# A change to a kernel

A Trainium2 kernel in Tile for eight cores. Each change is traced through the code before it is run; then its result is given, and at the end why.

## The inputs

From the reference program:

~~~python
D_MODEL = 1024
BATCH = 1
SEQ = 1024
DEPTH = 2
GRID_W = 64
RET_HEADS = 4
RET_DK = 128
RET_DV = 128
RET_CHUNK = 128
NA_HEADS = 8
NA_DH = 64
NA_KH = 8
NA_KW = 16
GQA_HEADS = 8
GQA_KV_HEADS = 2
GQA_DH = 64
Q_BLOCK = 128
ROPE_THETA = 10000.0
RMS_EPS = 1e-6
LN_EPS = 1e-5
RET_W = RET_HEADS * RET_DV
NA_W = NA_HEADS * NA_DH
GQA_W = GQA_HEADS * GQA_DH
GQA_KV_W = GQA_KV_HEADS * GQA_DH
IN_SEGMENTS = (
    ("ret_q", RET_HEADS * RET_DK, False),
    ("ret_k", RET_HEADS * RET_DK, False),
    ("ret_v", RET_W, True),
    ("ret_z", RET_W, False),
    ("na_q", NA_W, False),
    ("na_k", NA_W, False),
    ("na_v", NA_W, True),
    ("na_z", NA_W, False),
    ("gqa_q", GQA_W, False),
    ("gqa_k", GQA_KV_W, False),
    ("gqa_v", GQA_KV_W, True),
    ("gqa_z", GQA_W, False),
    ("gate_a", D_MODEL, False),
    ("gate_b", D_MODEL, False),
    ("gate_c", D_MODEL, False),
)
D_IN = sum(s for _, s, _ in IN_SEGMENTS)
~~~

The reference program's inputs, by name, type and shape, before any split over the cores:

~~~text
x: bfloat16 [1, 1024, 1024]
w_in: bfloat16 [2, 1024, 8448]
ret_theta_fwd: bfloat16 [2, 4]
ret_theta_bwd: bfloat16 [2, 4]
ret_gn_gain: bfloat16 [2, 512]
na_rpb: bfloat16 [2, 8, 15, 31]
gqa_q_norm: bfloat16 [2, 64]
gqa_k_norm: bfloat16 [2, 64]
w_branch_a: bfloat16 [2, 512, 1024]
w_branch_b: bfloat16 [2, 512, 1024]
w_branch_c: bfloat16 [2, 512, 1024]
w_out: bfloat16 [2, 1024, 1024]
ln_gain: bfloat16 [2, 1024]
ln_bias: bfloat16 [2, 1024]
~~~

## The kernel

This version passes the check below.

~~~python
import contextlib
import math
import numpy as np
import concourse.bass as bass
from concourse import mybir
from concourse.masks import make_identity
from concourse.kernels.custom_comms.mesh import tile_mesh_allgather_device, tile_mesh_alltoall_device
BF = mybir.dt.bfloat16
F16 = mybir.dt.float16
F32 = mybir.dt.float32
I32 = mybir.dt.int32
ALU = mybir.AluOpType
ACTF = mybir.ActivationFunctionType
X = mybir.AxisListType.X
G8 = [list(range(8))]
ALL = ("core_a", "core_b", "hbm")
DEPTH = 2
L = 1024
D = 1024
ALPHA = (2.0 * DEPTH) ** 0.25
NEG = -1.0e30
SCR = 128.0 ** -0.5
SEG = {}
_o = 0
for _n, _s in (("rq", 512), ("rk", 512), ("rv", 512), ("rz", 512), ("nq", 512), ("nk", 512), ("nv", 512),
               ("nz", 512), ("cq", 512), ("ck", 128), ("cv", 128), ("cz", 512), ("ga", 1024), ("gb", 1024), ("gc", 1024)):
    SEG[_n] = _o
    _o += _s
KB0 = [0, 0, 0, 1, 2, 3, 4, 4]
NKB = [4, 4, 5, 5, 5, 5, 4, 4]
QI = [[i for i in range(8) if KB0[i] <= kb < KB0[i] + NKB[i]] for kb in range(8)]
POFF = [sum(len(QI[j]) for j in range(kb)) for kb in range(9)]
def input_shard_spec():
    return {
        "x": (None, ALL, None),
        "na_rpb": (None, ALL, None, None),
        "ret_theta_fwd": (None, ("core_a", "core_b")),
        "ret_theta_bwd": (None, ("core_a", "core_b")),
        "ret_gn_gain": (None, ("core_a", "core_b")),
    }
def _tables():
    t = np.arange(L, dtype=np.float32)
    inv = 1.0 / (10000.0 ** np.linspace(0.0, 1.0, 64, dtype=np.float32))
    ang = t[:, None] * inv[None, :]
    c, s = np.cos(ang), np.sin(ang)
    lay = lambda a: np.ascontiguousarray(a.reshape(-1, 128, a.shape[-1]).transpose(1, 0, 2)).astype(np.float32)
    half = np.zeros((2, 128, 1040), np.float32)
    for h in range(2):
        half[h, :, 0:256] = lay(c[512 * h:512 * h + 512]).reshape(128, 256)
        half[h, :, 256:512] = lay(s[512 * h:512 * h + 512]).reshape(128, 256)
        tl = np.arange(512, dtype=np.float32)
        dq = 512 - tl if h == 0 else tl + 1
        dk = 511 - tl if h == 0 else tl
        half[h, :, 528:1040] = dq[None, :]
        half[h, :, 512:516] = dk.reshape(4, 128).T
        half[h, :, 516] = h
        half[h, :, 517] = 1 - h
    n = 16
    iax = 10000.0 ** (-np.arange(n, dtype=np.float32) / n)
    row, col = np.floor(t / 64), t % 64
    a = np.concatenate([row[:, None] * iax, col[:, None] * iax], -1)
    ac, as_ = np.cos(a), np.sin(a)
    g = lay(np.concatenate([ac, ac, -as_, as_], -1))
    gk = np.zeros((8, 128, 2, 128), np.float32)
    for p in range(8):
        b = 4 * (p % 2) + 2 * ((p // 2) % 2)
        gk[p] = g[:, b:b + 2]
    q = np.arange(64)
    cs = np.clip(q - 8, 0, 48)
    k = np.arange(64)
    ok = (k[None] >= cs[:, None]) & (k[None] < cs[:, None] + 16)
    cm = np.where(ok, 0.0, NEG).astype(np.float32)
    cm = np.concatenate([cm, cm], 0)
    return half, g, gk, cm
def kernel(tc, ins, outs):
    nc = tc.nc
    pid = nc.partition_id()
    half_np, g_np, gk_np, cm_np = _tables()
    half_d = nc.inline_tensor(half_np, "t_half")
    g_d = nc.inline_tensor(g_np, "t_g")
    gk_d = nc.inline_tensor(gk_np, "t_gk")
    cm_d = nc.inline_tensor(cm_np, "t_cm")
    scr = nc.dram_tensor("rpb_scr", [15, DEPTH, 64, 160], BF)
    w_in = ins["w_in"]
    rh = pid // 2
    kvh = pid // 4
    half = pid % 2
    mate = (pid // 2) * 2 + 1 - pid % 2
    qoff = ((pid // 2) % 2) * 2
    with contextlib.ExitStack() as es:
        P1 = es.enter_context(tc.sbuf_pool(name="const", bufs=1))
        PW = es.enter_context(tc.sbuf_pool(name="wts", bufs=1))
        PA = es.enter_context(tc.sbuf_pool(name="act", bufs=1))
        P2 = es.enter_context(tc.sbuf_pool(name="work", bufs=2))
        PSB = es.enter_context(tc.psum_pool(name="psb", bufs=2))
        PSM = es.enter_context(tc.psum_pool(name="psm", bufs=2))
        PSA = es.enter_context(tc.psum_pool(name="psa", bufs=2))
        def big():
            return PSB.tile([128, 1024], F32, tag="big", name="big")
        def mm():
            return PSM.tile([128, 512], F32, tag="mm", name="mm")
        def acc(shape, dt=F32):
            return PSA.tile(shape, dt, tag="acc", name="acc")
        xrow = PA.tile([128, D], BF, name="xrow", tag="xnb")
        nc.sync.dma_start(out=xrow[:], in_=ins["x"][0])
        ident = P1.tile([128, 128], BF, name="ident")
        make_identity(nc, ident[:])
        def load_w1(l):
            wr = w_in[l].rearrange("(k p) c -> p k c", p=128)
            wn = PW.tile([128, 8, 128], BF, tag="wn", name="wn")
            wret = PW.tile([128, 8, 512], BF, tag="wret", name="wret")
            wkv = PW.tile([128, 8, 128], BF, tag="wkv", name="wkv")
            ws = PW.tile([128, 8, 256], BF, tag="ws", name="ws")
            def ld(dst, off, n, idx):
                nc.sync.dma_start(out=dst, in_=wr[:, :, bass.ds(idx * n + off, n)])
            ld(wn[:, :, 0:64], SEG["nq"], 64, pid)
            ld(wn[:, :, 64:128], SEG["nk"], 64, pid)
            for j, n in enumerate(("rq", "rk", "rv", "rz")):
                ld(wret[:, :, 128 * j:128 * j + 128], SEG[n], 128, rh)
            ld(wkv[:, :, 0:64], SEG["ck"], 64, kvh)
            ld(wkv[:, :, 64:128], SEG["cv"], 64, kvh)
            for j, n in enumerate(("cq", "nv", "nz", "cz")):
                ld(ws[:, :, 64 * j:64 * j + 64], SEG[n], 64, pid)
            return wn, wret, wkv, ws
        def load_w2(l):
            wr = w_in[l].rearrange("(k p) c -> p k c", p=128)
            wg = PW.tile([128, 8, 3, 128], BF, tag="wg", name="wg")
            for j in range(3):
                nc.sync.dma_start(out=wg[:, :, j, :], in_=wr[:, :, bass.ds(pid * 128 + SEG["ga"] + 1024 * j, 128)])
            wxa = PW.tile([128, 4, 128], BF, tag="wxa", name="wxa")
            nc.sync.dma_start(out=wxa[:], in_=ins["w_branch_a"][l].rearrange("(h d) c -> d h c", d=128)[:, :, bass.ds(pid * 128, 128)])
            wx = [wxa]
            for n in ("w_branch_b", "w_branch_c"):
                t = PW.tile([128, 8, 128], BF, tag="wx" + n[-1], name="wx")
                for a in range(2):
                    nc.sync.dma_start(out=t[64 * a:64 * a + 64], in_=ins[n][l].rearrange("(h d) c -> d h c", d=64)[:, :, bass.ds(pid * 128, 128)])
                wx.append(t)
            return wg, wx
        def load_wo(l):
            wo = PA.tile([128, 8, 1024], BF, tag="xa", name="wo")
            for q in range(2):
                nc.sync.dma_start(out=wo[:, 4 * q:4 * q + 4, :], in_=ins["w_out"][l][q * 512:q * 512 + 512, :].rearrange("(k p) c -> p k c", p=128))
            return wo
        def rsqrt(v, n, tag):
            y = P2.tile([128, n], F32, tag=tag + "y", name="y")
            t = P2.tile([128, n], F32, tag=tag + "t", name="t")
            nc.vector.tensor_scalar(out=y[:].bitcast(I32), in0=v.bitcast(I32), scalar1=-0.5, scalar2=1597463007.0, op0=ALU.mult, op1=ALU.add)
            for _ in range(3):
                nc.vector.tensor_tensor(out=t[:], in0=y[:], in1=y[:], op=ALU.mult)
                nc.vector.scalar_tensor_tensor(out=t[:], in0=t[:], scalar=-0.5, in1=v, op0=ALU.mult, op1=ALU.mult)
                nc.vector.scalar_tensor_tensor(out=y[:], in0=t[:], scalar=1.5, in1=y[:], op0=ALU.add, op1=ALU.mult)
            return y
        def bc(ap, shape):
            return ap.to_broadcast(shape)
        def gather_x(src, gb):
            pt = acc([128, 8, 128], BF)
            for k in range(8):
                nc.tensor.transpose(pt[:, k, :], src[:, k * 128:(k + 1) * 128], ident[:])
            xo = PA.tile([128, 2, 4, 128], BF, tag="xo", name="xo")
            if gb is None:
                for h in range(2):
                    nc.vector.tensor_copy(xo[:, h], pt[:, 4 * h:4 * h + 4])
            else:
                for k in range(8):
                    o = xo[:, k // 4, k % 4, :]
                    if k % 2:
                        nc.scalar.activation(o, pt[:, k, :], ACTF.Identity, bias=gb[1][:, k:k + 1], scale=gb[0][:, k:k + 1])
                    else:
                        nc.vector.tensor_scalar(out=o, in0=pt[:, k, :], scalar1=gb[0][:, k:k + 1], scalar2=gb[1][:, k:k + 1], op0=ALU.mult, op1=ALU.add)
            xa = PA.tile([128, 2, 8, 4, 128], BF, tag="xa", name="xa")
            xav = [xa[:, h].rearrange("p r k c -> p r (k c)") for h in range(2)]
            with tc.collective(replica_groups=G8, shared_outs=xav, sems=2) as cc:
                incs = []
                for h in range(2):
                    incs.append(cc.remote_dma_broadcast_einops(xav[h], xo[:, h].rearrange("p k c -> p (k c)"), remote_sem=cc.sems[h], repeat="R p f -> S p R f"))
                for h in range(2):
                    cc.wait_inc(cc.sems[h], incs[h], acquire=[xav[h]])
            return xa
        xa = gather_x(xrow, None)
        W1 = load_w1(0)
        pad = P1.tile([15, DEPTH, 160], BF, name="pad")
        nc.vector.memset(pad[:], 0.0)
        nc.sync.dma_start(out=pad[:, :, 48:79], in_=ins["na_rpb"][:, 0].rearrange("l r c -> r l c"))
        htab = P1.tile([128, 528], F32, name="htab")
        nc.sync.dma_start(out=htab[:], in_=half_d[bass.ds(half, 1)].rearrange("o p c -> (o p) c")[:, 0:528])
        stg = PA.tile([128, 3, 896], F32, tag="pTn", name="stg")
        dq = PA.tile([128, 512], F32, tag="yb", name="dq")
        nc.sync.dma_start(out=dq[:], in_=half_d[bass.ds(half, 1)].rearrange("o p c -> (o p) c")[:, 528:1040])
        th = P1.tile([128, 2, DEPTH], BF, name="th")
        for j, n in enumerate(("ret_theta_fwd", "ret_theta_bwd")):
            nc.sync.dma_start(out=th[:, j, :], in_=ins[n].rearrange("l o -> (o l)").partition_broadcast(128))
        cmt = P1.tile([128, 64], F32, name="cmt")
        nc.sync.dma_start(out=cmt[:], in_=cm_d[:])
        for l in range(DEPTH):
            nc.sync.dma_start(out=scr[:, l], in_=pad[:, l, :].unsqueeze(1).to_broadcast([15, 64, 160]))
        qkg = P1.tile([128, DEPTH, 2, 64], BF, name="qkg")
        for j, n in enumerate(("gqa_q_norm", "gqa_k_norm")):
            nc.sync.dma_start(out=qkg[:, :, j, :], in_=ins[n][:, :].flatten().partition_broadcast(128).rearrange("p (l c) -> p l c", l=DEPTH))
        gkt = P1.tile([128, 2, 128], F32, name="gkt")
        nc.sync.dma_start(out=gkt[:], in_=gk_d[bass.ds(pid, 1)].rearrange("o p r c -> (o p) r c"))
        gnb = P1.tile([128, DEPTH, 128], BF, name="gnb")
        nc.sync.dma_start(out=gnb[:], in_=ins["ret_gn_gain"][:, :].flatten().partition_broadcast(128).rearrange("p (l c) -> p l c", l=DEPTH))
        tts = []
        for l in range(DEPTH):
            tt = P1.tile([128, 16, 64], BF, name="tt", tag=f"tt{l}")
            nc.vector.memset(tt[:], 0.0)
            for a in range(2):
                s_ = bass.AP(scr, 64 * 160 * l + 63, [[159, 64], [160 * 64 * DEPTH, 15], [1, 64]])
                nc.sync.dma_start(out=tt[64 * a:64 * a + 64, a:a + 15, :], in_=s_)
            tts.append(tt)
        W2 = load_w2(0)
        lgT = P1.tile([128, 2, 8], BF, name="lgT")
        nc.sync.dma_start(out=lgT[:, 0], in_=ins["ln_gain"][0].rearrange("(k p) -> p k", p=128), allow_slow_non_contiguous=True)
        nc.sync.dma_start(out=lgT[:, 1], in_=ins["ln_bias"][0].rearrange("(k p) -> p k", p=128), allow_slow_non_contiguous=True)
        def load_ln(l):
            t = P1.tile([128, 2, D], BF, name="lgb", tag="lgb")
            nc.sync.dma_start(out=t[:, 0, :], in_=ins["ln_gain"][l].partition_broadcast(128))
            nc.sync.dma_start(out=t[:, 1, :], in_=ins["ln_bias"][l].partition_broadcast(128))
            return t
        lgT32 = P1.tile([128, 2, 8], F32, name="lgT32")
        nc.gpsimd.tensor_copy(lgT32[:], lgT[:])
        hc = htab[:, 516:517]
        nh = htab[:, 517:518]
        th32 = P1.tile([128, 2, DEPTH], F32, name="th32")
        nc.vector.tensor_copy(th32[:], th[:])
        tabs = P1.tile([128, 2, DEPTH], F32, name="tabs")
        nc.vector.tensor_scalar(out=tabs[:], in0=th32[:], scalar1=-1.0, scalar2=None, op0=ALU.mult)
        nc.vector.tensor_tensor(out=tabs[:], in0=tabs[:], in1=th32[:], op=ALU.min)
        nc.scalar.activation(tabs[:], tabs[:], ACTF.Exp)
        nc.scalar.activation(tabs[:], tabs[:], ACTF.Ln, bias=1.0)
        lw = P1.tile([128, 2, DEPTH], F32, name="lw")
        nc.vector.tensor_scalar(out=lw[:], in0=th32[:], scalar1=0.0, scalar2=None, op0=ALU.min)
        nc.vector.tensor_tensor(out=lw[:], in0=lw[:], in1=tabs[:], op=ALU.subtract)
        lwn = P1.tile([128, 2, DEPTH], F32, name="lwn")
        nc.vector.tensor_scalar(out=lwn[:], in0=lw[:], scalar1=-1.0, scalar2=None, op0=ALU.mult)
        lk = P1.tile([128, DEPTH], F32, name="lk")
        lq = P1.tile([128, DEPTH], F32, name="lq")
        nc.vector.tensor_scalar(out=lk[:], in0=lw[:, 1], scalar1=hc, scalar2=None, op0=ALU.mult)
        nc.vector.scalar_tensor_tensor(out=lk[:], in0=lw[:, 0], scalar=nh, in1=lk[:], op0=ALU.mult, op1=ALU.add)
        nc.vector.tensor_scalar(out=lq[:], in0=lw[:, 0], scalar1=hc, scalar2=None, op0=ALU.mult)
        nc.vector.scalar_tensor_tensor(out=lq[:], in0=lw[:, 1], scalar=nh, in1=lq[:], op0=ALU.mult, op1=ALU.add)
        dif = stg[:, 2, :]
        nc.gpsimd.iota(dif, pattern=[[1, 896]], base=-384, channel_multiplier=-1, allow_small_or_imprecise_dtypes=True)
        cosr = htab[:, 0:256].rearrange("p (r c) -> p r c", r=4)
        sinr = htab[:, 256:512].rearrange("p (r c) -> p r c", r=4)
        def ret_tables(l):
            st = P2.tile([128, 896], BF, name="strip", tag="strip")
            e = stg
            nc.vector.tensor_scalar(out=e[:, 0], in0=dif, scalar1=0.0, scalar2=lw[:, 0, l:l + 1], op0=ALU.max, op1=ALU.mult)
            nc.vector.tensor_scalar(out=e[:, 1], in0=dif, scalar1=0.0, scalar2=lwn[:, 1, l:l + 1], op0=ALU.min, op1=ALU.mult)
            nc.vector.scalar_tensor_tensor(out=e[:, 0], in0=e[:, 0], scalar=math.log(SCR), in1=e[:, 1], op0=ALU.add, op1=ALU.add)
            nc.scalar.activation(st[:], e[:, 0], ACTF.Exp)
            wq = P2.tile([128, 512], BF, name="wq", tag="wq")
            nc.vector.tensor_scalar(out=e[:, 1, 0:512], in0=dq[:], scalar1=lq[:, l:l + 1], scalar2=math.log(SCR), op0=ALU.mult, op1=ALU.add)
            nc.scalar.activation(wq[:], e[:, 1, 0:512], ACTF.Exp)
            wk = P2.tile([128, 4], F32, name="wk", tag="wk")
            nc.scalar.activation(wk[:], htab[:, 512:516], ACTF.Exp, scale=lk[:, l:l + 1])
            gnh = P2.tile([128, 128], F32, name="gnh", tag="gnh")
            nc.vector.tensor_scalar(out=gnh[:], in0=gnb[:, l, :], scalar1=0.5, scalar2=None, op0=ALU.mult)
            return st, wq, wk, gnh
        RT = [ret_tables(l) for l in range(DEPTH)]
        def na_tables(l):
            tm = tts[l]
            nc.gpsimd.tensor_tensor(out=tm[:], in0=tts[l][:], in1=bc(cmt[:].unsqueeze(1), [128, 16, 64]), op=ALU.add)
            bi = P2.tile([128, 10, 64], BF, name="bi", tag="bi")
            nc.vector.tensor_copy(bi[:], tm[:, 3:13, :])
            nc.vector.memset(bi[64:128, 0, :], NEG)
            nc.vector.memset(bi[0:64, 8, :], NEG)
            nc.vector.memset(bi[:, 9, :], NEG)
            return tm, bi
        def gqa_tables(l):
            g32 = P1.tile([128, 2, 2, 64], F32, name="g32", tag="g32")
            nc.vector.tensor_scalar(out=g32[:, 0, 0, :], in0=qkg[:, l, 0, :], scalar1=0.125, scalar2=None, op0=ALU.mult)
            nc.vector.tensor_copy(g32[:, 1, 0, :], qkg[:, l, 1, :])
            nc.vector.tensor_copy(g32[:, :, 1, 0:32], g32[:, :, 0, 32:64])
            nc.vector.tensor_copy(g32[:, :, 1, 32:64], g32[:, :, 0, 0:32])
            gk = P2.tile([128, 2, 128], F32, name="gk", tag="gk")
            nc.gpsimd.tensor_tensor(out=gk[:], in0=gkt[:], in1=bc(g32[:, 1].rearrange("p t c -> p (t c)").unsqueeze(1), [128, 2, 128]), op=ALU.mult)
            gq = PA.tile([128, 8, 128], F32, name="gq", tag="gq")
            nc.sync.dma_start(out=gq[:], in_=g_d[:])
            nc.gpsimd.tensor_tensor(out=gq[:], in0=gq[:], in1=bc(g32[:, 0].rearrange("p t c -> p (t c)").unsqueeze(1), [128, 8, 128]), op=ALU.mult)
            return gq, gk
        vt = PA.tile([128, 2, 8, 66], BF, name="vt")
        nc.vector.memset(vt[:, :, :, 64:66], 2.0)
        qTn = PA.tile([65, L], BF, name="qTn")
        kTn = PA.tile([65, L], BF, name="kTn")
        qTg = PA.tile([65, L], BF, name="qTg")
        kTg = PA.tile([65, L], BF, name="kTg")
        nc.vector.memset(kTn[64:65, :], 1.0)
        nc.vector.memset(kTg[64:65, :], 1.0)
        ax = PA.tile([128, D], F32, tag="ax", name="ax")
        nc.gpsimd.tensor_scalar(out=ax[:], in0=xrow[:], scalar1=ALPHA, scalar2=None, op0=ALU.mult)
        def qk_norm_rope(dst, rawv, table, n):
            sq = P2.tile([128, n, 64], F32, tag=f"sq{n}", name="sq", bufs=1)
            nc.scalar.activation(sq[:], rawv, ACTF.Square)
            ss = P2.tile([128, n], F32, tag=f"ss{n}", name="ss")
            nc.vector.tensor_reduce(out=ss[:], in_=sq[:], axis=X, op=ALU.add)
            nc.vector.tensor_scalar(out=ss[:], in0=ss[:], scalar1=1.0 / 64.0, scalar2=1e-6, op0=ALU.mult, op1=ALU.add)
            t2 = P2.tile([128, n, 64], F32, tag=f"sq{n}", name="t2", bufs=1)
            nc.gpsimd.tensor_tensor(out=t2[:, :, 0:32], in0=rawv[:, :, 32:64], in1=table[:, :, 64:96], op=ALU.mult)
            nc.gpsimd.tensor_tensor(out=t2[:, :, 32:64], in0=rawv[:, :, 0:32], in1=table[:, :, 96:128], op=ALU.mult)
            t1 = P2.tile([128, n, 64], F32, tag=f"t1{n}", name="t1", bufs=1)
            nc.vector.tensor_tensor(out=t1[:], in0=rawv, in1=table[:, :, 0:64], op=ALU.mult)
            nc.vector.tensor_tensor(out=t1[:], in0=t1[:], in1=t2[:], op=ALU.add)
            rs_ = rsqrt(ss[:], n, f"rg{n}")
            nc.vector.tensor_tensor(out=dst, in0=t1[:], in1=bc(rs_[:].unsqueeze(2), [128, n, 64]), op=ALU.mult)
        def send_o(src_rows, n, tag):
            pt = acc([128, n, 128], BF)
            for j in range(n):
                nc.tensor.transpose(pt[:, j, :], src_rows[:, 128 * j:128 * j + 128], ident[:])
            oT = P2.tile([128, n, 128], BF, tag="oT" + tag, name="oT", bufs=1)
            nc.scalar.copy(oT[:], pt[:])
            og = PA.tile([128, 8, n * 128], BF, tag={"a": "oga", "b": "sraw", "c0": "kva", "c1": "gq"}[tag], name="og")
            tile_mesh_allgather_device(tc, og[:], oT[:].rearrange("p j c -> p (j c)"), "R p f -> S p R f", replica_groups=G8)
            return og
        for l in range(DEPTH):
            wn, wret, wkv, ws = W1
            wg, wx = W2
            def xl(r, k):
                return xa[:, k // 4, r, k % 4, :]
            def xr(h, k):
                return xa[:, k // 4, 4 * h:4 * h + 4, k % 4, :]
            xh = PA.tile([128, 2, 4, 512], BF, tag="xh", name="xh")
            xav = xa[:].rearrange("p h r k c -> p h r (k c)")
            nc.vector.memset(qTn[64:65, :], 0.0)
            nc.vector.memset(qTg[64:65, :], 0.0)
            for q in range(2):
                nc.vector.tensor_copy(xh[:, q], xav[:, q, bass.ds(half * 4, 4), :])
            xq = PA.tile([128, 2, 2, 512], BF, tag="sT", name="xq")
            for q in range(2):
                nc.vector.tensor_copy(xq[:, q], xh[:, q, bass.ds(qoff, 2), :])
            for hh in range(2):
                pn = mm()
                for k in range(8):
                    nc.tensor.matmul(pn[:], lhsT=wn[:, k, :], rhs=xr(hh, k), start=(k == 0), stop=(k == 7))
                nc.scalar.mul(qTn[0:64, hh * 512:hh * 512 + 512], pn[0:64, :], 0.125)
                nc.vector.tensor_copy(kTn[0:64, hh * 512:hh * 512 + 512], pn[64:128, :])
            strip, wq, wk, gnh = RT[l]
            raw = PA.tile([128, 4, 512], F32, tag="raw", name="raw")
            rqk = PA.tile([128, 4, 2, 128], BF, tag="rqk", name="rqk")
            vr = PA.tile([128, 4, 128], BF, tag="vr", name="vr")
            kw = PA.tile([128, 4, 128], BF, tag="kw", name="kw")
            for r in range(4):
                pb = mm()
                for k in range(8):
                    nc.tensor.matmul(pb[:], lhsT=xh[:, k // 4, r, 128 * (k % 4):128 * (k % 4) + 128], rhs=wret[:, k, :], start=(k == 0), stop=(k == 7))
                nc.scalar.copy(raw[:, r, :], pb[:])
            for h in range(2):
                rr = slice(2 * h, 2 * h + 2)
                s4 = raw[:, rr, 0:256].rearrange("p r (s t c) -> p r s t c", s=2, t=2)
                t1 = P2.tile([128, 2, 2, 2, 64], F32, tag="rt1", name="rt1")
                t2 = P2.tile([128, 2, 2, 2, 64], F32, tag="rt2", name="rt2")
                for r in range(2):
                    cb = bc(cosr[:, 2 * h + r].unsqueeze(1), [128, 4, 64])
                    sb_ = bc(sinr[:, 2 * h + r].unsqueeze(1), [128, 2, 64])
                    nc.vector.tensor_tensor(out=t1[:, r].rearrange("p s t c -> p (s t) c"), in0=s4[:, r].rearrange("p s t c -> p (s t) c"), in1=cb, op=ALU.mult)
                    nc.gpsimd.tensor_tensor(out=t2[:, r, :, 0, :], in0=s4[:, r, :, 1, :], in1=sb_, op=ALU.mult)
                    nc.gpsimd.tensor_tensor(out=t2[:, r, :, 1, :], in0=s4[:, r, :, 0, :], in1=sb_, op=ALU.mult)
                d4 = rqk[:, rr].rearrange("p r s (t c) -> p (r s) t c", t=2)
                t1v = t1[:].rearrange("p r s t c -> p (r s) t c")
                t2v = t2[:].rearrange("p r s t c -> p (r s) t c")
                nc.vector.tensor_tensor(out=d4[:, :, 0, :], in0=t1v[:, :, 0, :], in1=t2v[:, :, 0, :], op=ALU.subtract)
                nc.vector.tensor_tensor(out=d4[:, :, 1, :], in0=t1v[:, :, 1, :], in1=t2v[:, :, 1, :], op=ALU.add)
            nc.scalar.copy(vr[:], raw[:, :, 256:384])
            nc.vector.tensor_tensor(out=kw[:], in0=rqk[:, :, 1, :], in1=bc(wk[:].unsqueeze(2), [128, 4, 128]), op=ALU.mult)
            GQ, GK = gqa_tables(l)
            kvx = PA.tile([128, 384], BF, tag="kvx", name="kvx")
            pk = acc([128, 2, 128])
            for r in range(2):
                for k in range(8):
                    nc.tensor.matmul(pk[:, r, :], lhsT=xq[:, k // 4, r, 128 * (k % 4):128 * (k % 4) + 128], rhs=wkv[:, k, :], start=(k == 0), stop=(k == 7))
            kraw = P2.tile([128, 2, 128], F32, tag="kraw", name="kraw", bufs=1)
            nc.scalar.copy(kraw[:], pk[:])
            nc.gpsimd.tensor_copy(kvx[:, 256:384].rearrange("p (r c) -> p r c", r=2), kraw[:, :, 64:128])
            qk_norm_rope(kvx[:, 128:256].rearrange("p (r c) -> p r c", r=2), kraw[:, :, 0:64], GK, 2)
            pS = acc([128, 128])
            for r in range(4):
                nc.tensor.matmul(pS[:], lhsT=kw[:, r, :], rhs=vr[:, r, :], start=(r == 0), stop=(r == 3))
            nc.scalar.copy(kvx[:, 0:128], pS[:])
            kva = PA.tile([128, 8, 384], BF, tag="kva", name="kva")
            tile_mesh_allgather_device(tc, kva[:], kvx[:], "R p f -> S p R f", replica_groups=G8)
            TM, BI = na_tables(l)
            nm = P2.tile([128, 8], BF, tag="nm", name="nm")
            for i in range(8):
                ps = big()
                n = NKB[i] * 128
                k0 = KB0[i] * 128
                bt = BI[:].rearrange("p m c -> p (m c)") if 2 <= i <= 5 else TM[:, 2 * (KB0[i] - i) + 7:2 * (KB0[i] - i) + 7 + 2 * NKB[i], :].rearrange("p m c -> p (m c)")
                for c0 in range(0, n, 512):
                    c1 = min(n, c0 + 512)
                    nc.tensor.matmul(ps[:, c0:c1], lhsT=qTn[:, i * 128:i * 128 + 128], rhs=kTn[:, k0 + c0:k0 + c1], start=True, stop=False)
                    nc.tensor.matmul(ps[:, c0:c1], lhsT=ident[:], rhs=bt[:, c0:c1], start=False, stop=True)
                nc.vector.tensor_reduce(out=nm[:, i:i + 1], in_=ps[:, 0:n], axis=X, op=ALU.max, negate=True)
            kTr = PA.tile([128, 4, 128], BF, tag="kTr", name="kTr")
            qTr = PA.tile([128, 4, 128], BF, tag="qTr", name="qTr")
            qTw = PA.tile([128, 512], BF, tag="qTw", name="qTw")
            for s, dst in ((1, kTr), (0, qTr)):
                pt = acc([128, 4, 128], BF)
                for r in range(4):
                    nc.tensor.transpose(pt[:, r, :], rqk[:, r, s, :], ident[:])
                nc.scalar.copy(dst[:], pt[:])
            nc.vector.tensor_tensor(out=qTw[:], in0=qTr[:].rearrange("p r c -> p (r c)"), in1=wq[:], op=ALU.mult)
            sraw = PA.tile([128, 8, 256], F32, tag="sraw", name="sraw")
            sz = PA.tile([128, 8, 128], BF, tag="sz", name="sz")
            for r2 in range(4):
                pa = mm()
                pav = pa[:].rearrange("p (r c) -> p r c", r=2)
                for j in range(2):
                    for k in range(8):
                        nc.tensor.matmul(pav[:, j, :], lhsT=xl(2 * r2 + j, k), rhs=ws[:, k, :], start=(k == 0), stop=(k == 7))
                nc.scalar.copy(sraw[:, 2 * r2:2 * r2 + 2, :], pav)
            nc.gpsimd.tensor_copy(vt[:, 0, :, 0:64], sraw[:, :, 64:128])
            for h in range(2):
                hs = slice(4 * h, 4 * h + 4)
                tz = P2.tile([128, 4, 128], F32, tag="tz", name="tz", bufs=1)
                nc.scalar.activation(tz[:], sraw[:, hs, 128:256], ACTF.Tanh, scale=0.5)
                nc.vector.scalar_tensor_tensor(out=sz[:, hs, :], in0=tz[:], scalar=1.0, in1=sraw[:, hs, 128:256], op0=ALU.add, op1=ALU.mult)
            szr = PA.tile([128, 4, 128], F32, tag="szr", name="szr")
            nc.scalar.activation(szr[:], raw[:, :, 384:512], ACTF.Tanh, scale=0.5)
            nc.vector.scalar_tensor_tensor(out=szr[:], in0=szr[:], scalar=1.0, in1=raw[:, :, 384:512], op0=ALU.add, op1=ALU.mult)
            nc.gpsimd.tensor_tensor(out=szr[:], in0=szr[:], in1=bc(gnh[:].unsqueeze(1), [128, 4, 128]), op=ALU.mult)
            sT = PA.tile([128, 4, 512], BF, tag="sT", name="sT")
            for kb in range(4):
                ps = mm()
                nc.tensor.matmul(ps[:], lhsT=kTr[:, kb, :], rhs=qTr[:].rearrange("p r c -> p (r c)"), start=True, stop=True)
                o0 = 384 - 128 * kb
                nc.vector.tensor_tensor(out=sT[:, kb, :], in0=ps[:], in1=strip[:, o0:o0 + 512], op=ALU.mult)
            S_o = PA.tile([128, 1, 128], BF, tag="S_o", name="S_o")
            nc.vector.tensor_copy(S_o[:], kva[:, bass.ds(mate, 1), 0:128])
            po = acc([128, 4, 128])
            for i in range(4):
                for kb in range(4):
                    nc.tensor.matmul(po[:, i, :], lhsT=sT[:, kb, i * 128:i * 128 + 128], rhs=vr[:, kb, :], start=(kb == 0), stop=False)
                nc.tensor.matmul(po[:, i, :], lhsT=qTw[:, i * 128:i * 128 + 128], rhs=S_o[:, 0, :], start=False, stop=True)
            st6 = P2.tile([128, 4, 6], F32, tag="st6", name="st6")
            mv = P2.tile([128, 4, 2], F32, tag="mv", name="mv")
            for i in range(4):
                nc.vector.bn_stats(st6[:, i, :], po[:, i, :])
                nc.vector.bn_aggr(mv[:, i, :], st6[:, i, :])
            ve = P2.tile([128, 4], F32, tag="ve", name="ve")
            nc.vector.tensor_scalar(out=ve[:], in0=mv[:, :, 1], scalar1=1e-5, scalar2=None, op0=ALU.add)
            rr_ = rsqrt(ve[:], 4, "rr")
            on = P2.tile([128, 4, 128], F32, tag="on", name="on", bufs=1)
            for i in range(4):
                nc.vector.tensor_scalar(out=on[:, i, :], in0=po[:, i, :], scalar1=mv[:, i, 0:1], scalar2=rr_[:, i:i + 1], op0=ALU.subtract, op1=ALU.mult)
            sa = PA.tile([128, 4, 128], BF, tag="sa", name="sa")
            nc.gpsimd.tensor_tensor(out=sa[:], in0=on[:], in1=szr[:], op=ALU.mult)
            Oa = send_o(sa[:].rearrange("p r c -> p (r c)"), 4, "a")
            gqr = PA.tile([128, 8, 64], BF, tag="gqr", name="gqr")
            qk_norm_rope(gqr[:], sraw[:, :, 0:64], GQ, 8)
            pt = acc([64, 8, 128], BF)
            for r in range(8):
                nc.tensor.transpose(pt[:, r, :], gqr[:, r, :], ident[:])
            nc.scalar.copy(qTg[0:64, :].rearrange("p (r c) -> p r c", r=8), pt[:])
            for hh in range(2):
                pr = acc([128, 512])
                for j in range(4):
                    i = hh * 4 + j
                    nc.tensor.matmul(pr[:, j * 128:j * 128 + 128], lhsT=bc(nm[:, i:i + 1], [128, 128]), rhs=ident[:], start=True, stop=True)
                nc.scalar.copy(qTn[64:65, hh * 512:hh * 512 + 512], pr[64:65, :])
            pTn = PA.tile([128, 36, 128], BF, tag="pTn", name="pTn")
            for kb in range(8):
                ps = big()
                qs = QI[kb]
                n = len(qs) * 128
                for c0 in range(0, n, 512):
                    c1 = min(n, c0 + 512)
                    nc.tensor.matmul(ps[:, c0:c1], lhsT=kTn[:, kb * 128:kb * 128 + 128], rhs=qTn[:, qs[0] * 128 + c0:qs[0] * 128 + c1], start=True, stop=False)
                    for j in range(c0 // 128, c1 // 128):
                        i = qs[j]
                        d = kb - i
                        bt = BI[:, 2 * (d + 2):2 * (d + 2) + 2, :] if 2 <= i <= 5 else TM[:, 2 * d + 7:2 * d + 9, :]
                        nc.tensor.matmul(ps[:, j * 128:j * 128 + 128], lhsT=bt.rearrange("p m c -> p (m c)"), rhs=ident[:], start=False, stop=(j == c1 // 128 - 1))
                nc.scalar.activation(pTn[:, POFF[kb]:POFF[kb + 1], :], ps[:, 0:n].rearrange("p (j c) -> p j c", c=128), ACTF.Exp)
            sb = PA.tile([128, 8, 64], BF, tag="sb", name="sb")
            for hh in range(2):
                po = acc([128, 4, 66])
                for j in range(4):
                    i = hh * 4 + j
                    for kb in range(KB0[i], KB0[i] + NKB[i]):
                        nc.tensor.matmul(po[:, j, 0:65], lhsT=pTn[:, POFF[kb] + QI[kb].index(i), :], rhs=vt[:, 0, kb, 0:65], start=(kb == KB0[i]), stop=(kb == KB0[i] + NKB[i] - 1))
                rd = P2.tile([128, 4], F32, tag="rd", name="rd")
                nc.vector.reciprocal(rd[:], po[:, :, 64])
                for j in range(4):
                    i = hh * 4 + j
                    nc.vector.scalar_tensor_tensor(out=sb[:, i, :], in0=po[:, j, 0:64], scalar=rd[:, j:j + 1], in1=sz[:, i, 0:64], op0=ALU.mult, op1=ALU.mult)
            Ob = send_o(sb[:].rearrange("p r c -> p (r c)"), 4, "b")
            kg = PA.tile([128, 4, 128], BF, tag="kg", name="kg")
            nc.vector.tensor_copy(kg[:], kva[:, bass.ds(kvh * 4, 4), 128:256])
            nc.vector.tensor_copy(vt[:, 1, :, 0:64].rearrange("p (s r) c -> p s r c", r=2), kva[:, bass.ds(kvh * 4, 4), 256:384].rearrange("p s (r c) -> p s r c", r=2))
            pt = acc([64, 8, 128], BF)
            for r in range(8):
                nc.tensor.transpose(pt[:, r, :], kg[:, r // 2, 64 * (r % 2):64 * (r % 2) + 64], ident[:])
            nc.scalar.copy(kTg[0:64, :].rearrange("p (r c) -> p r c", r=8), pt[:])
            scb = PA.tile([128, 8, 64], BF, tag="scb", name="scb")
            Oc = []
            for hh in range(2):
                ng = P2.tile([128, 4], BF, tag="ng", name="ng")
                for j in range(4):
                    i = hh * 4 + j
                    ps = big()
                    for c in range(2):
                        nc.tensor.matmul(ps[:, c * 512:c * 512 + 512], lhsT=qTg[:, i * 128:i * 128 + 128], rhs=kTg[:, c * 512:c * 512 + 512], start=True, stop=True)
                    nc.vector.tensor_reduce(out=ng[:, j:j + 1], in_=ps[:], axis=X, op=ALU.max, negate=True)
                pr = acc([128, 512])
                for j in range(4):
                    nc.tensor.matmul(pr[:, j * 128:j * 128 + 128], lhsT=bc(ng[:, j:j + 1], [128, 128]), rhs=ident[:], start=True, stop=True)
                nc.scalar.copy(qTg[64:65, hh * 512:hh * 512 + 512], pr[64:65, :])
                pT = PA.tile([128, 8, 512], BF, tag=("xh", "raw")[hh], name="pT")
                for kb2 in range(4):
                    ps = big()
                    for c in range(2):
                        kb = kb2 * 2 + c
                        nc.tensor.matmul(ps[:, c * 512:c * 512 + 512], lhsT=kTg[:, kb * 128:kb * 128 + 128], rhs=qTg[:, hh * 512:hh * 512 + 512], start=True, stop=True)
                    nc.scalar.activation(pT[:, kb2 * 2:kb2 * 2 + 2, :], ps[:].rearrange("p (b c) -> p b c", b=2), ACTF.Exp)
                po = acc([128, 4, 66])
                for j in range(4):
                    for kb in range(8):
                        nc.tensor.matmul(po[:, j, 0:65], lhsT=pT[:, kb, j * 128:j * 128 + 128], rhs=vt[:, 1, kb, 0:65], start=(kb == 0), stop=(kb == 7))
                rd = P2.tile([128, 4], F32, tag="rd", name="rd")
                nc.vector.reciprocal(rd[:], po[:, :, 64])
                for j in range(4):
                    i = hh * 4 + j
                    nc.vector.scalar_tensor_tensor(out=scb[:, i, :], in0=po[:, j, 0:64], scalar=rd[:, j:j + 1], in1=sz[:, i, 64:128], op0=ALU.mult, op1=ALU.mult)
                Oc.append(send_o(scb[:, 4 * hh:4 * hh + 4, :].rearrange("p r c -> p (r c)"), 2, f"c{hh}"))
            tg = PA.tile([128, 3, 8, 128], F16, tag="tg", name="tg")
            for b in range(3):
                for hh in range(2):
                    pg = mm()
                    for k in range(8):
                        nc.tensor.matmul(pg[:], lhsT=wg[:, k, b, :], rhs=xr(hh, k), start=(k == 0), stop=(k == 7))
                    nc.scalar.activation(tg[:, b, 4 * hh:4 * hh + 4, :], pg[:].rearrange("p (r c) -> p r c", r=4), ACTF.Tanh, scale=0.5)
            wo = load_wo(l)
            lgb = load_ln(l)
            ysum = PA.tile([128, 8, 128], F32, tag="sT", name="ysum")
            yb = PA.tile([128, 8, 128], F32, tag="yb", name="yb")
            py = big()
            for h in range(4):
                for hf in range(2):
                    nc.tensor.matmul(py[:, 512 * hf:512 * hf + 512], lhsT=wx[0][:, h, :], rhs=Oa[:, 2 * h + hf, :], start=(h == 0), stop=(h == 3))
            for hf in range(2):
                hs = slice(4 * hf, 4 * hf + 4)
                nc.vector.scalar_tensor_tensor(out=ysum[:, hs, :], in0=tg[:, 0, hs, :], scalar=1.0, in1=py[:, 512 * hf:512 * hf + 512].rearrange("p (r c) -> p r c", r=4), op0=ALU.add, op1=ALU.mult)
            py = big()
            for h in range(8):
                for a in range(2):
                    nc.tensor.matmul(py[:, 512 * a:512 * a + 512], lhsT=wx[1][64 * a:64 * a + 64, h, :], rhs=Ob[64 * a:64 * a + 64, h, :], start=(h == 0), stop=(h == 7))
            for a in range(2):
                par = lambda t: t.rearrange("p (j a) c -> p a j c", a=2)[:, a]
                nc.vector.scalar_tensor_tensor(out=par(yb[:]), in0=par(tg[:, 1]), scalar=1.0, in1=py[:, 512 * a:512 * a + 512].rearrange("p (j c) -> p j c", j=4), op0=ALU.add, op1=ALU.mult)
            nc.gpsimd.tensor_tensor(out=ysum[:], in0=ysum[:], in1=yb[:], op=ALU.add)
            py = big()
            yc = PA.tile([128, 8, 128], F32, tag="yb", name="yc")
            ys = PA.tile([128, 8, 128], BF, tag="ys", name="ys")
            for hh in range(2):
                for h in range(8):
                    for a in range(2):
                        nc.tensor.matmul(py[:, 512 * a + 256 * hh:512 * a + 256 * hh + 256], lhsT=wx[2][64 * a:64 * a + 64, h, :], rhs=Oc[hh][64 * a:64 * a + 64, h, :], start=(h == 0), stop=(h == 7))
                hs = slice(4 * hh, 4 * hh + 4)
                jp = lambda t: t.rearrange("p (j a) c -> p a j c", a=2)
                pyv = py[:].rearrange("p (a j c) -> p a j c", a=2, j=4)[:, :, 2 * hh:2 * hh + 2, :]
                for a in range(2):
                    nc.vector.scalar_tensor_tensor(out=jp(yc[:, hs])[:, a], in0=jp(tg[:, 2, hs])[:, a], scalar=1.0, in1=pyv[:, a], op0=ALU.add, op1=ALU.mult)
                nc.vector.tensor_tensor(out=ys[:, hs, :], in0=ysum[:, hs, :], in1=yc[:, hs, :], op=ALU.add)
            yr = PA.tile([128, 8, 128], BF, tag="yr", name="yr")
            tile_mesh_alltoall_device(tc, yr[:], ys[:], replica_groups=G8)
            if l + 1 < DEPTH:
                W1 = load_w1(l + 1)
            hT = PA.tile([128, D], F32, tag="yb", name="hT")
            s6 = P2.tile([128, 2, 6], F32, tag="s6", name="s6")
            for nh_ in range(2):
                cs = slice(nh_ * 512, nh_ * 512 + 512)
                po = mm()
                for m in range(8):
                    nc.tensor.matmul(po[:], lhsT=yr[:, m, :], rhs=wo[:, m, cs], start=(m == 0), stop=(m == 7))
                nc.vector.scalar_tensor_tensor(out=hT[:, cs], in0=po[:], scalar=0.5, in1=ax[:, cs], op0=ALU.mult, op1=ALU.add)
                nc.vector.bn_stats(s6[:, nh_, :], hT[:, cs])
            mv = P2.tile([128, 2], F32, tag="mvl", name="mvl")
            nc.vector.bn_aggr(mv[:], s6[:].rearrange("p a b -> p (a b)"))
            ve = P2.tile([128, 1], F32, tag="vel", name="vel")
            nc.vector.tensor_scalar(out=ve[:], in0=mv[:, 1:2], scalar1=1e-5, scalar2=None, op0=ALU.add)
            rl = rsqrt(ve[:], 1, "rl")
            if l + 1 < DEPTH:
                xnb = PA.tile([128, D], BF, tag="xnb", name="xnb")
                nc.vector.tensor_scalar(out=xnb[:], in0=hT[:], scalar1=mv[:, 0:1], scalar2=rl[:], op0=ALU.subtract, op1=ALU.mult)
                xa = gather_x(xnb, (lgT32[:, 0], lgT32[:, 1]))
                W2 = load_w2(l + 1)
                nc.vector.tensor_scalar(out=hT[:], in0=hT[:], scalar1=mv[:, 0:1], scalar2=rl[:], op0=ALU.subtract, op1=ALU.mult)
                nc.gpsimd.tensor_tensor(out=hT[:], in0=hT[:], in1=lgb[:, 0, :], op=ALU.mult)
                nc.gpsimd.tensor_tensor(out=hT[:], in0=hT[:], in1=lgb[:, 1, :], op=ALU.add)
                ax = PA.tile([128, D], F32, tag="ax", name="ax")
                nc.gpsimd.tensor_scalar(out=ax[:], in0=hT[:], scalar1=ALPHA, scalar2=None, op0=ALU.mult)
            else:
                nc.vector.tensor_scalar(out=hT[:], in0=hT[:], scalar1=mv[:, 0:1], scalar2=rl[:], op0=ALU.subtract, op1=ALU.mult)
                nc.vector.tensor_tensor(out=hT[:], in0=hT[:], in1=lgb[:, 0, :], op=ALU.mult)
                ob = PA.tile([128, D], BF, tag="xnb", name="ob")
                nc.vector.tensor_tensor(out=ob[:], in0=hT[:], in1=lgb[:, 1, :], op=ALU.add)
                fin = PA.tile([128, 8, 1024], BF, tag="xa", name="fin")
                tile_mesh_allgather_device(tc, fin[:], ob[:], "R p f -> S p R f", replica_groups=G8)
                for q in range(4):
                    nc.sync.dma_start(out=outs[0][0, q * 256:q * 256 + 256, :].rearrange("(r p) f -> p r f", p=128), in_=fin[:, 2 * q:2 * q + 2, :])
~~~

## The check

Each version is built for the chip and then run in the instruction-level simulator with its race detector on. The run must end, and the outputs must be finite and agree with the reference within bounds. A version can fail by a data race, a semaphore race, a deadlock, NaN or inf, wrong values, a read of memory that it has not written, or a refusal by the build. The simulator fills memory that was never written with NaN and refuses most reads of bytes that still belong to an earlier tile. Tile gives a tile its slot at its first write; tiles of one tag take their slots in the order in which the code first writes them, while other ready work may be reordered; a deadlock over slots is found when the kernel is built.

## Change 1, to the kernel above

~~~diff
--- before.py
+++ after.py
@@ -80,7 +80,7 @@
     g_d = nc.inline_tensor(g_np, "t_g")
     gk_d = nc.inline_tensor(gk_np, "t_gk")
     cm_d = nc.inline_tensor(cm_np, "t_cm")
-    scr = nc.dram_tensor("rpb_scr", [15, DEPTH, 64, 160], BF)
+    scr = nc.dram_tensor("rpb_scr", [15, DEPTH, 160], BF)
     w_in = ins["w_in"]
     rh = pid // 2
     kvh = pid // 4
@@ -105,7 +105,7 @@
         nc.sync.dma_start(out=xrow[:], in_=ins["x"][0])
         ident = P1.tile([128, 128], BF, name="ident")
         make_identity(nc, ident[:])
-        def load_w1(l):
+        def load_w1(l, gate=None):
             wr = w_in[l].rearrange("(k p) c -> p k c", p=128)
             wn = PW.tile([128, 8, 128], BF, tag="wn", name="wn")
             wret = PW.tile([128, 8, 512], BF, tag="wret", name="wret")
@@ -113,15 +113,24 @@
             ws = PW.tile([128, 8, 256], BF, tag="ws", name="ws")
             def ld(dst, off, n, idx):
                 nc.sync.dma_start(out=dst, in_=wr[:, :, bass.ds(idx * n + off, n)])
-            ld(wn[:, :, 0:64], SEG["nq"], 64, pid)
-            ld(wn[:, :, 64:128], SEG["nk"], 64, pid)
-            for j, n in enumerate(("rq", "rk", "rv", "rz")):
-                ld(wret[:, :, 128 * j:128 * j + 128], SEG[n], 128, rh)
-            ld(wkv[:, :, 0:64], SEG["ck"], 64, kvh)
-            ld(wkv[:, :, 64:128], SEG["cv"], 64, kvh)
-            for j, n in enumerate(("cq", "nv", "nz", "cz")):
-                ld(ws[:, :, 64 * j:64 * j + 64], SEG[n], 64, pid)
-            return wn, wret, wkv, ws
+            def first():
+                ld(wn[:, :, 0:64], SEG["nq"], 64, pid)
+                ld(wn[:, :, 64:128], SEG["nk"], 64, pid)
+            def second():
+                if gate is not None:
+                    nc.vector.tensor_copy(wret[0:1, 0, :].rearrange("p (j c) -> p j c", j=4)[:, :, 0:1], gate[0:1, 1, 3, 124:128].unsqueeze(2))
+                for j, n in enumerate(("rq", "rk", "rv", "rz")):
+                    ld(wret[:, :, 128 * j:128 * j + 128], SEG[n], 128, rh)
+                if gate is not None:
+                    nc.vector.tensor_copy(wkv[0:1, 0, :].rearrange("p (j c) -> p j c", j=2)[:, :, 0:1], gate[0:1, 1, 3, 124:126].unsqueeze(2))
+                ld(wkv[:, :, 0:64], SEG["ck"], 64, kvh)
+                ld(wkv[:, :, 64:128], SEG["cv"], 64, kvh)
+            def third():
+                if gate is not None:
+                    nc.vector.tensor_copy(ws[0:1, 0, :].rearrange("p (j c) -> p j c", j=4)[:, :, 0:1], gate[0:1, 1, 3, 124:128].unsqueeze(2))
+                for j, n in enumerate(("cq", "nv", "nz", "cz")):
+                    ld(ws[:, :, 64 * j:64 * j + 64], SEG[n], 64, pid)
+            return (wn, wret, wkv, ws), (first, second, third)
         def load_w2(l):
             wr = w_in[l].rearrange("(k p) c -> p k c", p=128)
             wg = PW.tile([128, 8, 3, 128], BF, tag="wg", name="wg")
@@ -175,39 +184,46 @@
                     incs.append(cc.remote_dma_broadcast_einops(xav[h], xo[:, h].rearrange("p k c -> p (k c)"), remote_sem=cc.sems[h], repeat="R p f -> S p R f"))
                 for h in range(2):
                     cc.wait_inc(cc.sems[h], incs[h], acquire=[xav[h]])
-            return xa
-        xa = gather_x(xrow, None)
-        W1 = load_w1(0)
+            return xa, xo
         pad = P1.tile([15, DEPTH, 160], BF, name="pad")
         nc.vector.memset(pad[:], 0.0)
         nc.sync.dma_start(out=pad[:, :, 48:79], in_=ins["na_rpb"][:, 0].rearrange("l r c -> r l c"))
+        th = P1.tile([128, 2, DEPTH], BF, name="th")
+        for j, n in enumerate(("ret_theta_fwd", "ret_theta_bwd")):
+            nc.sync.dma_start(out=th[:, j, :], in_=ins[n].rearrange("l o -> (o l)").partition_broadcast(128))
         htab = P1.tile([128, 528], F32, name="htab")
         nc.sync.dma_start(out=htab[:], in_=half_d[bass.ds(half, 1)].rearrange("o p c -> (o p) c")[:, 0:528])
         stg = PA.tile([128, 3, 896], F32, tag="pTn", name="stg")
         dq = PA.tile([128, 512], F32, tag="yb", name="dq")
         nc.sync.dma_start(out=dq[:], in_=half_d[bass.ds(half, 1)].rearrange("o p c -> (o p) c")[:, 528:1040])
-        th = P1.tile([128, 2, DEPTH], BF, name="th")
-        for j, n in enumerate(("ret_theta_fwd", "ret_theta_bwd")):
-            nc.sync.dma_start(out=th[:, j, :], in_=ins[n].rearrange("l o -> (o l)").partition_broadcast(128))
+        xa, xo0 = gather_x(xrow, None)
+        W1, parts = load_w1(0, xo0)
+        parts[0]()
+        nc.sync.dma_start(out=scr[:], in_=pad[:])
         cmt = P1.tile([128, 64], F32, name="cmt")
         nc.sync.dma_start(out=cmt[:], in_=cm_d[:])
-        for l in range(DEPTH):
-            nc.sync.dma_start(out=scr[:, l], in_=pad[:, l, :].unsqueeze(1).to_broadcast([15, 64, 160]))
         qkg = P1.tile([128, DEPTH, 2, 64], BF, name="qkg")
         for j, n in enumerate(("gqa_q_norm", "gqa_k_norm")):
             nc.sync.dma_start(out=qkg[:, :, j, :], in_=ins[n][:, :].flatten().partition_broadcast(128).rearrange("p (l c) -> p l c", l=DEPTH))
+        gnb = P1.tile([128, DEPTH, 128], BF, name="gnb")
+        nc.sync.dma_start(out=gnb[:], in_=ins["ret_gn_gain"][:, :].flatten().partition_broadcast(128).rearrange("p (l c) -> p l c", l=DEPTH))
         gkt = P1.tile([128, 2, 128], F32, name="gkt")
         nc.sync.dma_start(out=gkt[:], in_=gk_d[bass.ds(pid, 1)].rearrange("o p r c -> (o p) r c"))
-        gnb = P1.tile([128, DEPTH, 128], BF, name="gnb")
-        nc.sync.dma_start(out=gnb[:], in_=ins["ret_gn_gain"][:, :].flatten().partition_broadcast(128).rearrange("p (l c) -> p l c", l=DEPTH))
+        parts[1]()
         tts = []
         for l in range(DEPTH):
             tt = P1.tile([128, 16, 64], BF, name="tt", tag=f"tt{l}")
             nc.vector.memset(tt[:], 0.0)
             for a in range(2):
-                s_ = bass.AP(scr, 64 * 160 * l + 63, [[159, 64], [160 * 64 * DEPTH, 15], [1, 64]])
+                s_ = bass.AP(scr, 160 * l + 63, [[-1, 64], [160 * DEPTH, 15], [1, 64]])
                 nc.sync.dma_start(out=tt[64 * a:64 * a + 64, a:a + 15, :], in_=s_)
             tts.append(tt)
+        def load_gq():
+            gq = PA.tile([128, 8, 128], F32, name="gq", tag="gq")
+            nc.sync.dma_start(out=gq[:], in_=g_d[:])
+            return gq
+        gq0 = load_gq()
+        parts[2]()
         W2 = load_w2(0)
         lgT = P1.tile([128, 2, 8], BF, name="lgT")
         nc.sync.dma_start(out=lgT[:, 0], in_=ins["ln_gain"][0].rearrange("(k p) -> p k", p=128), allow_slow_non_contiguous=True)
@@ -276,8 +292,7 @@
             nc.vector.tensor_copy(g32[:, :, 1, 32:64], g32[:, :, 0, 0:32])
             gk = P2.tile([128, 2, 128], F32, name="gk", tag="gk")
             nc.gpsimd.tensor_tensor(out=gk[:], in0=gkt[:], in1=bc(g32[:, 1].rearrange("p t c -> p (t c)").unsqueeze(1), [128, 2, 128]), op=ALU.mult)
-            gq = PA.tile([128, 8, 128], F32, name="gq", tag="gq")
-            nc.sync.dma_start(out=gq[:], in_=g_d[:])
+            gq = gq0 if l == 0 else load_gq()
             nc.gpsimd.tensor_tensor(out=gq[:], in0=gq[:], in1=bc(g32[:, 0].rearrange("p t c -> p (t c)").unsqueeze(1), [128, 8, 128]), op=ALU.mult)
             return gq, gk
         vt = PA.tile([128, 2, 8, 66], BF, name="vt")
@@ -530,6 +545,10 @@
                     for k in range(8):
                         nc.tensor.matmul(pg[:], lhsT=wg[:, k, b, :], rhs=xr(hh, k), start=(k == 0), stop=(k == 7))
                     nc.scalar.activation(tg[:, b, 4 * hh:4 * hh + 4, :], pg[:].rearrange("p (r c) -> p r c", r=4), ACTF.Tanh, scale=0.5)
+            if l + 1 < DEPTH:
+                W1, parts = load_w1(l + 1)
+                for f in parts:
+                    f()
             wo = load_wo(l)
             lgb = load_ln(l)
             ysum = PA.tile([128, 8, 128], F32, tag="sT", name="ysum")
@@ -564,8 +583,6 @@
                 nc.vector.tensor_tensor(out=ys[:, hs, :], in0=ysum[:, hs, :], in1=yc[:, hs, :], op=ALU.add)
             yr = PA.tile([128, 8, 128], BF, tag="yr", name="yr")
             tile_mesh_alltoall_device(tc, yr[:], ys[:], replica_groups=G8)
-            if l + 1 < DEPTH:
-                W1 = load_w1(l + 1)
             hT = PA.tile([128, D], F32, tag="yb", name="hT")
             s6 = P2.tile([128, 2, 6], F32, tag="s6", name="s6")
             for nh_ in range(2):
@@ -583,7 +600,7 @@
             if l + 1 < DEPTH:
                 xnb = PA.tile([128, D], BF, tag="xnb", name="xnb")
                 nc.vector.tensor_scalar(out=xnb[:], in0=hT[:], scalar1=mv[:, 0:1], scalar2=rl[:], op0=ALU.subtract, op1=ALU.mult)
-                xa = gather_x(xnb, (lgT32[:, 0], lgT32[:, 1]))
+                xa, _ = gather_x(xnb, (lgT32[:, 0], lgT32[:, 1]))
                 W2 = load_w2(l + 1)
                 nc.vector.tensor_scalar(out=hT[:], in0=hT[:], scalar1=mv[:, 0:1], scalar2=rl[:], op0=ALU.subtract, op1=ALU.mult)
                 nc.gpsimd.tensor_tensor(out=hT[:], in0=hT[:], in1=lgb[:, 0, :], op=ALU.mult)
~~~

### Trace

1. Hunks in order.
   - `scr` shrinks from `[15, DEPTH, 64, 160]` to `[15, DEPTH, 160]` (DRAM).
   - `load_w1` takes `gate`, splits its loads into `first/second/third`, adds three one-partition VectorE copies into `wret`, `wkv`, `ws`, and returns a pair.
   - `gather_x` returns `xa, xo`. The first gather moves after the `pad`, `th`, `htab` and `dq` loads.
   - The two replicated writes of `scr` become one copy. `gnb` moves before `gkt`. The `scr` read gets steps `[-1, 64], [320, 15], [1, 64]`.
   - `gq` is loaded early by `load_gq` for layer 0 (tag "gq").
   - `load_w1(l + 1)` moves from after the all-to-all to after the gate matmuls.
   - The later `gather_x` call unpacks two values.

2. The `scr` write: `nc.sync.dma_start(out=scr[:], in_=pad[:])`. Both sides are 15 x 2 x 160 bf16. The source starts at partition 0, with the partition in dim 0 only. `pad` is zeroed by `nc.vector.memset(pad[:], 0.0)` and then columns 48:79 are loaded. All 4800 elements therefore exist before the copy, and Tile orders the three accesses by tile.

3. The `scr` read, by numbers. Old flat index: 10240l + 63 + 159p + 20480r + c. Since 159p = 160p - p, this is replica row p of (r, l), column 63 - p + c. Every replica row held the pad row, so the value was pad[r, l, 63 - p + c]. New index: 160l + 63 - p + 320r + c. Row (r, l) starts at 320r + 160l, so the column is again 63 - p + c.
   - p=0, c=0: column 63. p=63, c=0: column 0. p=0, c=63: column 126. All lie in 0..159.
   - Lowest index: l=0, r=0, p=63, c=0 gives 0. Highest: l=1, r=14, p=0, c=63 gives 160 + 63 + 4480 + 63 = 4766, below 4800.
   
   The values are identical and nothing is read out of bounds.

4. Is a negative step legal in a DMA? It is on the DRAM side, on the outermost dim, with the last dim contiguous. The destination `tt[64 * a:64 * a + 64, a:a + 15, :]` keeps 64 partitions in dim 0 with matching counts 64, 15, 64. The Trainium skill's DMA page warns about SBUF-side patterns that step partitions in later dims and about destinations naming an element twice. Neither applies: the source is DRAM and a source may repeat. That page does not state whether a DRAM step may be negative, so a builder refusal stays a residual possibility. Descriptors: 64 x 15 runs of 128 bytes, far below 65,535 per engine.

5. Is the `scr` read ordered after its write? The single write covers all 4800 elements. The read begins at 160l + 63 and steps back to 160l. Even a tracker that took only the start or the positive extent would find overlap with a write of the whole tensor. The same handle `scr` backs both accesses, so the dependency arises wherever DRAM tensors are tracked at all. How the tracker reads a backward step is not printed.

6. The gate copies, shapes. `gate[0:1, 1, 3, 124:128]` is `[1, 4]`, and `unsqueeze(2)` makes `[1, 4, 1]`. `wret[0:1, 0, :]` is `[1, 512]`, split j=4 and c=128, first column: `[1, 4, 1]`. `wkv[0:1, 0, :]` is `[1, 128]`, j=2 and c=64: `[1, 2, 1]`, against `124:126`. `ws[0:1, 0, :]` is `[1, 256]`, j=4 and c=64: `[1, 4, 1]`. All are bf16 in SBUF on VectorE, starting at partition 0, with 2-byte alignment. There is one SBUF input each, so no quadrant question arises.

7. Do the gate values survive into the weights? They sit at k=0, partition 0, columns 0, 128, 256, 384 of `wret`. Each is then covered by `ld(wret[:, :, 128 * j:128 * j + 128], ...)`, which writes all partitions and k. `wkv` columns 0 and 64 are covered by its two loads, and `ws` columns 0, 64, 128, 192 by its four. This is a write after write through tiles, and Tile makes each DMA wait for the copy. The final bytes are the weights.

8. Who writes `gate` before it is read? `parts[1]()` runs after `gather_x(xrow, None)`. With `gb is None`, `nc.vector.tensor_copy(xo[:, h], pt[:, 4 * h:4 * h + 4])` at h=1 writes `xo[:, 1]`, including [1, 3, 124:128]. The remote broadcasts only read `xo`, so the copies are read beside read. The next tile of tag "xo" is first written in the layer-0 tail, after these readers in code order, so its release includes them.

9. Can the gating form a cycle? The sync queue holds `wret` loads behind a VectorE copy. That copy needs the `xo` copies, which need the PE transposes, which need `xrow` and `ident`. `xrow` is the first sync DMA and `ident` needs none of the gated loads. The VectorE work ahead of the gates in code is the `pad` memset and the `xo` copies; `tt` memsets precede only the `ws` gate and need nothing. The chain has no edge back. The broadcast needs peers' `xa` slots, which have no earlier owner in layer 0.

10. The moved `th`, `htab`, `dq`, `gnb` and `gkt` loads keep their names, tiles and sources. `dq` (tag "yb") and `stg` (tag "pTn") are still first among their tags, and `th` is still read later by `th32`.

11. `gq0`. Slot sequence of tag "gq": `gq0`, then `og` of "c1" in layer 0, then `load_gq()` in layer 1, then `og` again. This is the old sequence. Layer 0 takes `gq0 if l == 0`, loaded once from `g_d` and scaled in place once; layer 1 reloads. No bytes are added, since the tag had one slot in both versions.

12. `load_w1(l + 1)` earlier. At l=0 the names `wn, wret, wkv, ws` were unpacked at the loop head, so rebinding `W1` changes none of them. Last layer-0 readers: `wn` in the qTn/kTn matmuls, `wret` in `raw`, `wkv` in `pk`, `ws` in `sraw`, all above the new place. The new tiles take slots once those PE reads finish. The sync loads that follow, `load_wo` and `load_ln`, wait behind work already issued earlier, so there is no cycle. `gate` is None, so no VectorE copy is added here. `for f in parts: f()` runs all three parts and fills all four tiles. `f` shadows nothing used later.

13. Both callers of the changed returns agree: `xa, xo0 = gather_x(...)`, `W1, parts = load_w1(...)`, and `xa, _ = gather_x(...)`. In layer 0 `parts[0]`, `[1]` and `[2]` are each called once before the loop, so no weight bytes stay unwritten. `tt` and `cmt` still precede their uses.

14. Weighing. The index arithmetic is identical, gated bytes are overwritten, lifetimes close and no slot order changes. The riskiest new access is the `[-1, 64]` read of `scr`; its values and bounds close at indices 0 to 4766, and the whole-tensor write orders it. What remains is whether the builder accepts a backward DRAM step, for which no line shows a refusal. The forecast is a pass.

Verdict before the run: it passes the check (chance of passing: 83 in 100).

### Result

The version was refused by the build.

~~~text
ValueError: I-186: neuron-cc cannot compile the DMA traced at kernel.py:247. Its source access pattern on rpb_scr is [[-1, 64], [320, 15], [1, 64]] ([step, count] in elements, after Bass reshaped it to match the other side), starting at element 63. Dim 0 has a step of -1, and only a later dim may step backwards through DRAM. Issue one DMA for each step of dim 0, or copy in forward order and reorder afterwards (a matmul with a flipped identity reverses the partitions of finite values).
~~~

## Trying a fix

The message names kernel.py:247, the read of rpb_scr with source pattern [[-1, 64], [320, 15], [1, 64]] from element 63, the l=0 form of 160 * l + 63. Dim 0 feeds the partitions of `tt` and steps by -1; only a later dim may step backwards through DRAM. The change set this off by replacing the replica read, whose step was 159, with a read of the compact `scr`. Trace step 4 judged that step legal. Partition p needs pad[r, 63 - p + c], so a repair can read forwards and reverse partitions afterwards. Starting at 160 * l with step 1 gives row q the value pad[r, q + c]; a flipped identity takes q = 63 - p. Doing this at the read keeps the small `scr` and its single write. No other printed DMA steps backwards.

~~~diff
--- before.py
+++ after.py
@@ -81,4 +81,6 @@
     gk_d = nc.inline_tensor(gk_np, "t_gk")
     cm_d = nc.inline_tensor(cm_np, "t_cm")
+    fl_np = np.tile(np.eye(64, dtype=np.float32)[::-1], (1, 2))
+    fl_d = nc.inline_tensor(fl_np, "t_fl")
     scr = nc.dram_tensor("rpb_scr", [15, DEPTH, 160], BF)
     w_in = ins["w_in"]
@@ -203,4 +205,9 @@
         cmt = P1.tile([128, 64], F32, name="cmt")
         nc.sync.dma_start(out=cmt[:], in_=cm_d[:])
+        fl32 = PA.tile([64, 128], F32, tag="szr", name="fl32")
+        nc.sync.dma_start(out=fl32[:], in_=fl_d[:])
+        flip = PA.tile([64, 128], BF, tag="gqr", name="flip")
+        nc.vector.tensor_copy(flip[:], fl32[:])
+        hk = PA.tile([64, DEPTH, 15, 64], BF, tag="raw", name="hk")
         qkg = P1.tile([128, DEPTH, 2, 64], BF, name="qkg")
         for j, n in enumerate(("gqa_q_norm", "gqa_k_norm")):
@@ -215,7 +222,12 @@
             tt = P1.tile([128, 16, 64], BF, name="tt", tag=f"tt{l}")
             nc.vector.memset(tt[:], 0.0)
+            s_ = bass.AP(scr, 160 * l, [[1, 64], [160 * DEPTH, 15], [1, 64]])
+            nc.sync.dma_start(out=hk[:, l], in_=s_)
+            hkv = hk[:, l].rearrange("p r c -> p (r c)")
+            pf = big()
+            for c0, c1 in ((0, 512), (512, 960)):
+                nc.tensor.matmul(pf[:, c0:c1], lhsT=flip[:], rhs=hkv[:, c0:c1], start=True, stop=True)
             for a in range(2):
-                s_ = bass.AP(scr, 160 * l + 63, [[-1, 64], [160 * DEPTH, 15], [1, 64]])
-                nc.sync.dma_start(out=tt[64 * a:64 * a + 64, a:a + 15, :], in_=s_)
+                nc.vector.tensor_copy(tt[64 * a:64 * a + 64, a:a + 15, :], pf[64 * a:64 * a + 64, 0:960].rearrange("p (r c) -> p r c", c=64))
             tts.append(tt)
         def load_gq():
~~~

Every DRAM step is now forward, and the highest index stays 4766. Each output sums one bf16 value times 1 with zeros, so the table is unchanged. The 960 columns fit two PSUM banks, each matmul in one. `hk`, `fl32` and `flip` borrow the larger slots of "raw", "szr" and "gqr" before layer 0 uses them, adding no SBUF bytes. The remaining risks are the overlapping forward source, and a scheduling or gate fault that the refusal hid. Chance of passing: 85 in 100.

The patched version passed the check.

The build accepted the forward read, and values and race checks passed with the flip. The run did not show the patched version working on a chip. The patch cures the fault for the check and keeps the compact `scr` with its single write. It gives up the direct load of `tt`, which now waits for TensorE and two VectorE copies per layer. The layer 0 writes of `raw`, `szr` and `gqr` wait for the borrowed slots.

## Why change 1 failed

The rule that decides comes from the build's message: in a DRAM pattern only a dim after dim 0 may step backwards. The kernel before the change kept within it by storing 64 replicas of each row, 160 elements apart. A step of 159 then moved forward in memory and one column back. With one row per (r, l), only a negative step could walk the columns back in partition order within one DMA.

On a chip. The build refuses this version, so no program exists and nothing reaches a chip.

The trace in hindsight. Step 4 asked the deciding question and closed it wrongly: "It is on the DRAM side, on the outermost dim, with the last dim contiguous." Being outermost is what the build objects to. The step then kept a refusal as "a residual possibility", and step 14 set it aside because "no line shows a refusal". The absence of a prohibition was taken as permission.

The printed code gave a hint. The kernel before the change spent 64 copies of every row so that its pattern could use `[159, 64]`, a forward step. That does not state the rule, but it should have weighed more against the backward step. The columns 63 - p + c and the indices 0 to 4766 in step 3 recount correctly; they prove values and bounds, not legality.

Step 8 holds: `parts[1]()` runs after the gather, so the gate copies read written bytes. The patched version leaves those copies alone and passes.

To carry over. When a change gives a DMA a DRAM pattern with a negative step, check which dim carries it once the pattern is reshaped to match the other side: this build refuses a backward step in dim 0, even when every index is in bounds and the values are right.
